# A change to a kernel

A Trainium2 kernel in raw Bass. Each change is traced through the code before it is run; then its result is given, and at the end why.

## The inputs

From the reference program:

~~~python
D_MODEL = 1024
BATCH = 1
SEQ = 256
DEPTH = 2
CTX_LEN = 256
GRID_W = 64
N_MIXERS = 4
Q_BLOCK = 128
ROPE_THETA = 10000.0
NORM_EPS = 1e-6
N_MOD = 9
D_FF = 2816
NEG_INF = -1e30
DA_QK_DIM = 64
DA_HEADS = D_MODEL // (2 * DA_QK_DIM)
DA_V_DIM = 2 * DA_QK_DIM
DA_QKV = 2 * DA_HEADS * 2 * DA_QK_DIM + DA_HEADS * DA_V_DIM
GA_HEAD_DIM = 128
GA_HEADS = D_MODEL // GA_HEAD_DIM
GA_KV_HEADS = 2
MLA_HEADS = 16
MLA_Q_RANK = 256
MLA_KV_RANK = 128
MLA_NOPE_DIM = 64
MLA_ROPE_DIM = 32
MLA_V_DIM = 64
SWA_HEAD_DIM = 64
SWA_HEADS = D_MODEL // SWA_HEAD_DIM
SWA_KV_HEADS = 2
WINDOW = 128
BAND = Q_BLOCK + 2 * WINDOW
DEPTH_2 = 1
HEAD_DIM = 64
DSA_GROUPS = ((128, 1), (512, 4), (2048, 16))
DSA_HEADS_PER_GROUP = 4
DSA_HEADS = DSA_HEADS_PER_GROUP * len(DSA_GROUPS)
MOBA_HEADS = 8
MOBA_BLOCK = 256
MOBA_TOPK = 3
MOBA_Q_CHUNK = 64
D_FF_2 = ((8 * D_MODEL // 3 + 127) // 128) * 128
DSA_WIDTH = DSA_HEADS * HEAD_DIM
MOBA_WIDTH = MOBA_HEADS * HEAD_DIM
EPS = 1e-6
NEG = -1e30
def setup_inputs(seed=0):
    out = dict(first_inputs(seed))
    for name, value in second_inputs(seed + 1).items():
        if name != "x":
            out[name + "_2"] = value
    return out
def setup_inputs(seed=0):
    import zlib
    import numpy as np
    out = dict(_drawn_inputs(seed))
    spreads = {}
    factors = {'da_subln': 4.321,
     'ga_q_norm': 8.0,
     'ga_k_norm': 8.0,
     'norm_ffn1_2': 8.0,
     'norm_mix_2': 8.0,
     'norm_ffn2_2': 23.447,
     'norm_final_2': 8.123}
    for name, (base, spread) in spreads.items():
        noise = np.random.default_rng([zlib.crc32(name.encode()), seed]).standard_normal(out[name].shape)
        drawn = base * np.exp(spread * noise) if base else spread * noise
        out[name] = __import__('jax').numpy.asarray(drawn.astype(out[name].dtype))
    for name, factor in factors.items():
        out[name] = (out[name] * factor).astype(out[name].dtype)
    return out
~~~

## The kernel

This version passes the check below. Parts that the changes do not touch are left out, as marked.

~~~python
import numpy as np
import concourse.bass as bass
import concourse.mybir as mybir
D = 1024
CH = D // 128
CTX, SEQ = 256, 256
TOK = CTX + SEQ
FULL, LAT = slice(0, TOK), slice(CTX, TOK)
DFF = 2816
FCH = DFF // 128
EPS = 1e-6
MASKED = -1e30
GRID_W = 64
THETA = 10000.0
RING = 6
AHEAD = 4
# ... lines 17 to 22 stand in the diff
DSA_GROUPS = ((128, 1), (512, 4), (2048, 16))
DSA_HPG = 4
MOBA_HEADS, HEAD64 = 8, 64
LAMBDA_INIT = 0.2
MODS = 9 * CH
ADA_SLOTS = 4
ADA_FIRST = 2 * CH
ADA_FREE = 4
ADA_OUT = (3, 3, 3, 3, 2, 2)
COL = {}
_at = 0
for _name, _n in (("norm_g", 2 * 6 * CH), ("norm2", 4 * CH), ("subln", 1), ("qnorm", 1), ("knorm", 1),
                  ("slopes", 20), ("lambda", 4 * DA_QK), ("ada_b", 2 * MODS)):
    COL[_name] = _at
    _at += _n
NCOL = _at
TAB = {"ident": 0, "rot": 128, "da_cos": 256, "da_sin": 512, "ga_cos": 768, "ga_sin": 1024}
NTAB = 1280
DIST = {("dsa", 0): 0, ("dsa", 1): 384, ("moba", 0): 1152, ("moba", 1): 1280}
NDIST = 1536
def halves(tok):
    return [LAT, slice(0, CTX)] if tok == FULL else [LAT]
def sub_blocks():
    spec = [("ffn", FULL, FULL, 0, 0), ("da", FULL, FULL, 0, 1), ("ffn", FULL, FULL, 0, 2),
            ("ffn", FULL, FULL, 1, 0), ("ga", FULL, LAT, 1, 1), ("ffn", LAT, LAT, 1, 2),
            ("ffn", LAT, LAT, None, 0), ("b2", LAT, LAT, None, 1), ("ffn", LAT, LAT, None, 2)]
    ada, at = {}, ADA_FIRST
# ... lines 50 to 55 left out
    body_tiles = {"ffn": 2 * FCH, "da": 3 * DA_HEADS, "ga": 2 * GA_KV + GA_HEADS, "b2": 30 + 3 * CH}
    out, t, f, norms, sums, gated, pieces, added = [], 0, 0, 0, 0, 0, 0, 0
    for n, (kind, tok_in, tok_out, layer, part) in enumerate(spec):
        b = {"n": n, "kind": kind, "tok": tok_in, "tok_out": tok_out, "layer": layer, "part": part,
             "t_body": t, "t_out": t + body_tiles[kind], "f": f, "ada": ada.get(n, (0, 0, 0)),
             "np": norms - 2, "up": norms, "rp": sums, "gp": gated, "pc": pieces, "ac": added, "split": tok_out == FULL,
             "raw": tok_in == LAT, "shifted": kind == "ffn" and tok_in == LAT and layer is not None,
             "vp": sum(len(halves(x["tok"])) for x in out if not x["raw"]), "rn": sum(x["raw"] and x["kind"] == "ffn" for x in out),
# ... lines 64 to 66 left out
        if layer is not None:
            gated += len(halves(tok_out))
            pieces += len(b["pieces"])
            added += len(b["pieces"]) - (not b["split"])
        b["out_tiles"] = 3 * CH if kind == "ffn" else CH
        t = b["t_out"] + b["out_tiles"]
        f += kind == "ffn"
        out.append(b)
    cols = [TW] * t
    for b in out:
        if b["kind"] == "ffn":
            cols[b["t_out"]:b["t_out"] + 3 * CH] = [128 * (k1 - k0) for k0, k1 in out_parts("ffn")] * CH
# ... lines 79 to 81 left out
def out_pieces(kind, tok):
    if tok == LAT:
        return [(j, LAT, {"ffn": 4 + j % 2, "b2": j % 2, "ga": (0, 1, 4, 5)[j % 4]}[kind]) for j in range(CH)]
    if kind == "ffn":
        tail = [(j, half) for half in halves(FULL) for j in range(6, CH)]
        return [(j, FULL, 4 + j % 2) for j in range(6)] + [(j, half, (4, 5, 0, 1)[i]) for i, (j, half) in enumerate(tail)]
    return [(2, LAT, 4), (3, LAT, 5), (0, FULL, 0), (1, FULL, 1)] + [(j, LAT, 4 + j % 2) for j in range(4, CH)] \
        + [(j, slice(0, CTX), (0, 1, 4, 5)[(j - 2) % 4]) for j in range(2, CH)]
def out_parts(kind):
    return [(0, 8), (8, 15), (15, 22)] if kind == "ffn" else [(0, 8)]
# ... lines 92 to 95 left out
def mixer_plan(kind, t0):
# ... lines 97 to 102 left out
    if kind == "da":
        for h in range(DA_HEADS):
# ... lines 105 to 107 left out
            sets.append({"s": h, "items": items, "q": items[:1], "k": items[1:2], "v": items[2:],
                         "units": [{"qt": qt, "keys": TOK if qt >= 2 else CTX, "ocol": qt * 128} for qt in tiles]})
# ... lines 110 to 128 left out
    for st in sets:
# ... lines 130 to 134 left out
        if kind == "da" and st["s"] == DA_HEADS - 1:
            st["outs"] = [{"s": st["s"], "tok": LAT, "after": U - 3}, {"s": st["s"], "tok": slice(0, CTX), "after": U - 1}]
# ... lines 137 to 169 left out
    def add_T(u):
        u["blocks"] = [(g, kt) for g in range(len(u["set"]["v"])) for kt in range(u["tiles"])]
        u["turns"] = []
        for a in range(0, len(u["blocks"]), 4):
            u["turns"].append(turns)
            add("T", (u, a, min(a + 4, len(u["blocks"]))))
        u["turn"] = turns - 1
    def add_part(part):
        nonlocal clock
        add("proj", part)
        clock += 1
        it, _, k1 = part
        if k1 == CH:
# ... lines 183 to 210 left out
    first = every[:3 if kind == "ga" else 4]
    begun = set(it["idx"] for it in first)
    add("first", first)
    clock += 16
    for it in first:
        if it["norm"] or it["rope"] or it["what"] == "v":
            pending.append(("ss" if it["norm"] else "rot" if it["rope"] else "vtr", it, clock))
    stream = [(it, k, k + 2) for it in every[len(first):] for k in range(0, CH, 2)]
    lead = stream[:LEAD[kind]] if kind != "b2" else parts(0)
    stream = stream[len(lead):]
    for part in lead:
        begun.add(part[0]["idx"])
        add_part(part)
# ... lines 224 to 228 left out
        last = sets[-1]["s"]
# ... lines 230 to 237 left out
    for U in range(len(units) + LAG):
# ... lines 239 to 257 left out
        for part in mine[:third]:
            add_part(part)
# ... lines 260 to 266 left out
        for part in mine[third:2 * third]:
            add_part(part)
# ... lines 269 to 286 left out
        for part in mine[2 * third:]:
            add_part(part)
# ... lines 289 to 294 left out
    return order, idx, len(first)
def build(nc, A):
# ... lines 297 to 307 left out
    MISC0 = RING0 + 2 * RING * TW * 4
# ... lines 309 to 322 left out
    final = take("final", [CH, SEQ])
    take, _ = region(GU0)
    gu_hi, gu_lo = take("gu_hi", [FCH, TOK], F32R), take("gu_lo", [FCH, TOK], F32R)
# ... lines 326 to 348 left out
    rope_a, rope_b = take("rope_a", [SEQ]), take("rope_b", [SEQ])
# ... lines 350 to 355 left out
    y_hi, y_lo = take("y_hi", [6, SEQ], F32R), take("y_lo", [6, SEQ], F32R)
    mg_hi, mg_lo = take("mg_hi", [CH, SEQ], F32R), take("mg_lo", [CH, SEQ], F32R)
# ... lines 358 to 360 left out
    take, _ = region(MIX0 - (2 * SEQ + 2 * 768 + 2 * 768 + 2048) * 4)
    sig_a, sig_b = take("sig_a", [2, SEQ]), take("sig_b", [2, SEQ])
    take, _ = region(RING0)
    w_raw, w_hi = take("w_raw", [RING, TW]), take("w_hi", [RING, TW], F32R)
    take, _ = region(RING0)
    w_lo = take("w_lo", [RING, TW], F32R)
# ... lines 367 to 379 left out
    small = take("small", [16])
    assert at[0] <= nc.sbuf_usable_end, at[0] - nc.sbuf_usable_end
    psum = nc.alloc_psum_tensor("psum", [128, 8, 512], F32)
    PVB, SUMS, RSTD = 2, 6, 7
    ITEM_BANKS = (2, 3, 4, 5)
    PAIR_BANKS = (2, 4, 0)
    TURN = (3, 7)
    ident, rot = tab[:, 0:128], tab[:, 128:256]
    eps = small[:, 0:1]
    neg_lam = small[:, 1:2]
    sem = nc.alloc_semaphore
    raw_landed = [sem(f"raw_landed{i}") for i in range(RING)]
    ada_landed = [sem(f"ada_landed{i}") for i in range(ADA_SLOTS)]
    hi_ready, lo_ready, tile_used = sem("hi_ready"), sem("lo_ready"), sem("tile_used")
    cond_in, tables_in, consts_in, dist_in = sem("cond_in"), sem("tables_in"), sem("consts_in"), sem("dist_in")
    h_in = [sem("h_low_in"), sem("h_high_in")]
    set_up = sem("set_up")
    silu_c_ready, ada_dot, m_done, coefs = sem("silu_c_ready"), sem("ada_dot"), sem("m_done"), sem("coefs")
    silu_t_ready, scale_step = sem("silu_t_ready"), sem("scale_step")
    scale_in, shift_in = [sem(f"scale_in{c}") for c in range(CH)], [sem(f"shift_in{c}") for c in range(CH)]
    first_sq, first_sum, first_rstd = sem("first_sq"), sem("first_sum"), sem("first_rstd")
    shift_sum, shift_ready = sem("shift_sum"), sem("shift_ready")
    lam_sum, lam_exp, lam_ready, lam_step = sem("lam_sum"), sem("lam_exp"), sem("lam_ready"), sem("lam_step")
    h_ready, hsq_ready, hacc_ready, hss_ready = sem("h_ready"), sem("hsq_ready"), sem("hacc_ready"), sem("hss_ready")
    lat_done = sem("lat_done")
    ln_done, rstd_h_ready, rstd_y_ready = sem("ln_done"), sem("rstd_h_ready"), sem("rstd_y_ready")
    shift_hi, shift_lo, bias_in = sem("shift_hi"), sem("shift_lo"), sem("bias_in")
# ... lines 407 to 412 stand in the diff
    out_ready, out_done = sem("out_ready"), sem("out_done")
    MS = {}
    for kind in ("da", "ga", "b2"):
        MS[kind] = {name: sem(f"{kind}_{name}") for name in (
            "proj_evac", "turn_ready", "turn_free0", "turn_free1", "rs_ready", "normed", "qk_ready", "s_ready", "biased",
            "max_part", "max_ready", "exp_done", "recip", "comb_part", "pc_ready", "pv_ready", "osq_ready",
            "o_evac", "on_ready", "ohi_ready", "olo_ready")}
    sig_ready, gate_part, gate_sum, mhi_ready, merged_ready = (sem("sig_ready"), sem("gate_part"), sem("gate_sum"),
                                                               sem("mhi_ready"), sem("merged_ready"))
    PAIR0, ADA0 = 2, 2
    def conds(b):
        if b["layer"] is None:
            return [(b["tok"], None)]
        both = [(slice(0, CTX), 2 * b["layer"] + 1), (LAT, 2 * b["layer"])]
        return [x for x in both if b["tok"] in (FULL, x[0])]
    def width(tok):
        return tok.stop - tok.start
    def ada_tile(phase, slot):
        if phase == "output":
            return ada_out[:, slot, :]
        return (ada_hi if slot < 2 else ada_lo)[:, slot % 2, :]
    def first_tile(n):
        return first_a[:, n, :] if n < 7 else first_b[:, n - 7, :]
    def u_count(b, p, c):
        return 2 * c + p + 1 if b["n"] == 0 else CH * (b["up"] + p) + c + 1
    def other(tok):
        return slice(0, CTX) if tok == LAT else LAT
    def v_count(b, p, c):
        return 2 * c + p + 1 if b["n"] == 0 else CH * (b["vp"] + p) + c + 1
    def norm_gain(b, m, c):
        if m is None:
            g = COL["norm2"] + b["part"] * CH + c
            return col[:, g:g + 1]
        return a_col[:, 3 * m + b["part"], c:c + 1]
    def gate_bank(j):
        return 2 * (j % 2)
    def branch_bank(j):
        return 4 + 2 * (j % 2)
    def raw_gain(b, c):
# ... lines 452 to 458 stand in the diff
        return mcol[:, m % 2, n:n + CH].rearrange("p (c o) -> p c o", o=1)
    def shift_of(b, m, c):
        n = MODS * b["layer"] + 3 * b["part"] * CH + c
        return mcol[:, m % 2, n:n + 1]
    def sq_of(c, tok):
        return sq[:, c % 2, tok]
    def tail_of(b, half):
        return [i for i, (_, tok, _) in enumerate(b["pieces"]) if tok == half]
    def summed(b, i):
        return b["ac"] + min(i + 1, len(b["pieces"]) - (not b["split"]))
    def two_halves(nb):
        return BLOCKS[nb["n"] - 1]["split"]
    def full_chunks(idx):
        return range(2 * (idx - 3), 2 * (idx - 2)) if 3 <= idx < 7 else ()
    def bank_before(b, i):
        return max((k for k in range(i) if b["pieces"][k][2] == b["pieces"][i][2]), default=None)
    def piece_end(b, i):
        j, tok, _ = b["pieces"][i]
        if b["split"] and tok == LAT:
            splits = [x for x in BLOCKS if x["split"] and x["n"] < b["n"]]
            return lat_done, sum(len(tail_of(x, LAT)) for x in splits) + tail_of(b, LAT).index(i) + 1
        parts = len(out_parts(b["kind"]))
        return tile_used, b["t_out"] + parts * (j + 1)
    LATE = {"ffn": {"m": 0, "v3": 1}, "da": {"r1": 0, "r4": 1, "m": 2, "v0": 3, "v2": 4, "v4": 5}}
    def late_piece(b, point):
        n = LATE[b["kind"]].get(point) if b["split"] else None
        return None if n is None else tail_of(b, halves(FULL)[1])[n]
# ... lines 486 to 490 left out
    plans = {b["kind"]: mixer_plan(b["kind"], b["t_body"]) for b in BLOCKS if b["kind"] != "ffn"}
    def place_of(it):
        room = TOK if it["tok"] == FULL else 3 * SEQ
        return it["par"] * room + it.get("place", it["g"]) * SEQ
    def item_stage(it):
        n = width(it["tok"])
        if it["what"] == "v":
            off = it["g"] * SEQ
# ... lines 499 to 501 left out
    def latents(it):
        off = place_of(it) + width(it["tok"]) - SEQ
        return (q_st if it["what"] == "q" else k_st)[:, off:off + SEQ]
# ... lines 505 to 513 left out
    def pv_bank(kind, s, tok=LAT):
# ... lines 515 to 531 left out
    def _(sp):
        sp.dma_start(silu_t[:, :, :], A["cond_t"]).then_inc(cond_in, 16)
        for i in range(2):
            c = slice(4 * i, 4 * i + 4)
# ... lines 536 to 540 left out
        def load(src, t):
            if t >= RING:
                sp.wait_ge(tile_used, t - RING + 1)
            sp.dma_start(w_raw[:, t % RING, 0:COLS[t]], src).then_inc(raw_landed[t % RING], 16)
# ... lines 545 to 550 left out
        for c in range(CH):
            sp.dma_start(first_tile(c), A["ada_w"][CH + c]).then_inc(scale_in[c], 16)
            sp.dma_start(first_tile(CH + c), A["ada_shift"][c]).then_inc(shift_in[c], 16)
            if c + 1 < RING:
                load(A["ffn_in0"][c + 1], c + 1)
        sp.dma_start(tab[:, :], A["tables"]).then_inc(tables_in, 16)
        for b in BLOCKS:
            t0 = b["t_body"]
            if b["kind"] == "ffn":
                first, body_steps, out_tiles = b["ada"]
                dram = A[f"ffn_in{b['f']}"]
                if t0:
                    load_whole(dram, t0, 0, RING)
                if body_steps and t0:
                    sp.wait_ge(tile_used, t0)
                for k in range(2 * body_steps):
                    for x in range(2):
                        load_ada("body", first + 2 * k + x, (2 * k + x) % ADA_SLOTS)
                    load_whole(dram, t0, min(RING + 2 * k, 2 * FCH), min(RING + 2 * k + 2, 2 * FCH))
                load_whole(dram, t0, min(RING + 4 * body_steps, 2 * FCH), 2 * FCH)
                first += 4 * body_steps
                for j in range(CH):
                    row = A[f"ffn_out{b['f']}"][j]
                    for n, (k0, k1) in enumerate(out_parts("ffn")):
                        load(row[:, k0 * 128:k1 * 128], b["t_out"] + 3 * j + n)
                    if out_tiles and j < len(ADA_OUT):
                        sp.wait_ge(tile_used, b["t_out"])
                        sp.wait_ge(m_done, first)
                        for x in range(sum(ADA_OUT[:j]), sum(ADA_OUT[:j + 1])):
                            load_ada("output", first + x, x % ADA_SLOTS)
            elif b["kind"] == "b2":
                load_whole(A["b2_qkv"], t0, 0, RING)
                sp.wait_ge(tile_used, t0)
                sp.dma_start(dist[:, :], A["dist"]).then_inc(dist_in, 16)
                load_whole(A["b2_qkv"], t0, RING, 30)
# ... lines 586 to 598 left out
    def _(pool):
        def rest(t):
            slot, cols = t % RING, COLS[t]
            pool.wait_ge(hi_ready, t + 1)
            step = TW // 4 if any(0 <= t - b["t_body"] < RING + b["raw"] for b in BLOCKS) else cols
            for a in range(0, cols, step):
                w = slice(a, a + step)
# ... lines 606 to 612 left out
    def _(act):
        logs = [0]
        scalar = nc.scalar
        def head(t):
            slot, cols = t % RING, COLS[t]
            act.wait_ge(raw_landed[slot], 16 * (t // RING + 1))
            scalar.activation(w_hi[:, slot, 0:cols], w_raw[:, slot, 0:cols], ACT.Copy).then_inc(hi_ready, 1)
        def tile_done(t):
            act.wait_ge(tile_used, t + 1)
# ... lines 622 to 651 left out
        def rstd_h(nb, p, tok):
            act.wait_ge(hss_ready, nb["np"] + p + 1)
            total, kept = psum[:, RSTD, tok], rstd[:, tok]
            out, log = (kept, total) if nb.get("raw") else (total, kept)
# ... lines 656 to 659 left out
        def u_high(nb, p, tok, c):
            if nb["raw"]:
# ... lines 662 to 697 left out
        def transition(b, nb):
            t0 = nb["t_body"] if nb["n"] < len(BLOCKS) else N_TILES
            def at(point):
# ... lines 701 to 703 left out
                if b["split"] and point in HEADS_AT:
                    heads_to(t0 + HEADS_AT[point])
            for p, tok in enumerate(halves(b["tok_out"])):
                if b["layer"] is not None:
                    rstd_y(b, p, tok)
                    for c in range(CH):
                        if nb.get("raw"):
# ... lines 711 to 716 left out
                if nb.get("raw"):
                    heads_to(t0 + 5)
                rstd_h(nb, p, tok)
                if nb["n"] < len(BLOCKS):
                    for c in range(CH if not nb["raw"] else 0):
# ... lines 722 to 725 left out
        def ffn_body(b):
            tok, f, t0 = b["tok"], b["f"], b["t_body"]
            scalar.preload_act_table_set(SILU_SET)
            for m in range(FCH):
                gate, up, j = t0 + 2 * m, t0 + 2 * m + 1, m % 2
                tile_done(gate)
                if b["raw"]:
                    act.wait_ge(gate_scaled, FCH * b["rn"] + m + 1)
                    if b["shifted"]:
                        act.wait_ge(bias_in, 2 * m + 1)
                    if b["shifted"]:
# ... lines 737 to 745 left out
                if b["raw"] and m == 0:
                    heads_to(t0 + 7)
            scalar.preload_act_table_set(EXP_SET)
        def output(b):
            parts, pieces = out_parts(b["kind"]), b["pieces"]
            t_end = b["t_out"] + b["out_tiles"]
            if b["split"]:
                mine = [i for i in range(len(pieces)) if i not in tail_of(b, halves(FULL)[1])]
                for i in mine:
                    j, tok, _ = pieces[i]
                    if tok == LAT:
                        if i == mine[-2 if b["kind"] == "ffn" else -4]:
# ... lines 758 to 768 left out
            if nb.get("shifted"):
                act.wait_ge(m_done, 2 * MODS)
                for x in range(CTX - SHIFT_COLS, CTX):
                    scalar.activation(u_hi[:, :, x:x + 1], shifts_of(nb), ACT.Copy).then_inc(shift_hi, 1)
            for i, (j, tok, _) in enumerate(pieces):
# ... lines 774 to 779 left out
                if b["layer"] is None:
                    if nb.get("raw"):
                        u_high(nb, 0, LAT, j)
                    square(nb, 0, LAT, j)
        def mixer(b):
# ... lines 785 to 788 left out
            normed, last_oss = 0, None
            ss_turn = {}
            def evacuate(x):
                tile_done(x["t"])
                if b["raw"] and x["idx"] < RAW_ITEMS:
                    for c in full_chunks(x["idx"]):
                        act.wait_ge(full_v, c + 1)
                        scalar.activation(u_hi[:, c, FULL_U], h[:, c % 4, FULL_U], ACT.Copy).then_inc(full_hi, 1)
                    refill(x["t"])
                    return
                if b["raw"] and x["idx"] == RAW_ITEMS:
# ... lines 800 to 812 left out
            for op, x, turn in order:
                if op == "first":
# ... lines 815 to 819 left out
                elif op == "ss":
                    act.wait_ge(S["turn_ready"], turn + 1)
                    if normed:
                        act.wait_ge(S["normed"], normed)
                    normed += 1
# ... lines 825 to 839 left out
                elif op == "T":
# ... lines 841 to 844 left out
                    if kind == "da" and u["set"]["s"] == DA_HEADS - 1:
                        heads_to(min(b["t_out"] + 4 + u["U"] - u["set"]["first_unit"], b["t_out"] + RING - 1))
                elif op == "O":
# ... lines 848 to 857 left out
                    else:
                        for j in range(2):
                            p = slice(64 * j, 64 * j + 64)
# ... lines 861 to 870 left out
        def gates(b):
            scalar.preload_act_table_set(SIG_SET)
            t0 = b["t_body"] + 30
            for j in range(CH):
                for n, sig in ((0, sig_a), (1, sig_b)):
                    tile_done(t0 + 3 * j + n)
                    scalar.activation(sig[:, j % 2, :], psum[:, gate_bank(j) + n, 0:SEQ], ACT.Sigmoid).then_inc(sig_ready, 1)
# ... lines 878 to 882 left out
        for b in BLOCKS:
            if b["kind"] == "ffn":
# ... lines 885 to 892 left out
    def _(dve):
        vec = nc.vector
# ... lines 895 to 934 left out
        def ada_finish(n0, n1):
            dve.wait_ge(m_done, n1)
            for layer in range(2):
                for part in range(3):
                    scale, gate = (MODS * layer + (3 * part + w) * CH for w in (1, 2))
                    pre = COL["norm_g"] + (6 * layer + 2 * part) * CH
                    post = pre + CH
                    for c in range(2):
                        n = 3 * (2 * layer + c) + part
# ... lines 944 to 947 left out
                        if n0 < gate + CH <= n1:
                            vec.scalar_tensor_tensor(out=g_col[:, n, :], in0=mcol[:, c, gate:gate + CH],
                                                     scalar=1.0 if part == 1 else 0.5, in1=col[:, post:post + CH],
# ... lines 951 to 967 left out
        def v_part(nb, p, tok, c, r=None):
# ... lines 969 to 972 left out
        def u_low(nb, p, tok, c):
            (_, m), = conds({**nb, "tok": tok})
            dve.wait_ge(uhi_ready, u_count(nb, p, c))
            if nb["raw"]:
# ... lines 977 to 992 left out
        def piece(b, i):
# ... lines 994 to 996 left out
            if b["split"] or i + 1 < len(b["pieces"]):
# ... lines 998 to 1000 left out
            for part, m in conds({**b, "tok": tok}):
                gate = g_col[:, 3 * m + b["part"], j:j + 1]
                last = vec.tensor_scalar(y[:, j, part], psum[:, bank, part], gate, None, ALU.mult)
            last.then_inc(y_evac, 1)
        def transition(b, nb):
# ... lines 1006 to 1009 left out
            for p, tok in enumerate(halves(b["tok_out"])):
                here = at if p == 0 else lambda point: None
                if b["layer"] is not None:
# ... lines 1013 to 1015 left out
                    for c in range(CH):
# ... lines 1017 to 1021 left out
                        if nb.get("raw") and c:
                            u_low(nb, p, tok, c - 1)
                        here(f"r{c}")
                    if nb.get("raw"):
# ... lines 1026 to 1029 left out
                if nb.get("raw"):
# ... lines 1031 to 1041 left out
            one_more, g = stat[:, 0, :], COL["norm_g"]
            bias = COL["ada_b"] + CH
            vec.tensor_scalar(one_more, col[:, bias:bias + CH], 1.0, None, ALU.add).then_inc(scale_step, 1)
            dve.wait_ge(scale_step, 1)
            dve.wait_ge(silu_c_ready, 1)
            for c in range(CH):
                dve.wait_ge(scale_in[c], 16)
                for i in range(2):
                    dot(first_tile(c), i, 2 * c + i, 0, ada_sum[:, c % 2, i:i + 1], 0)
                dve.wait_ge(ada_dot, 2 * c + 2 + ADA0)
                vec.tensor_scalar(a_col[:, 0:6:3, c:c + 1], ada_sum[:, c % 2, :].rearrange("p (c o) -> p c o", o=1),
                                  one_more[:, c:c + 1], col[:, g + c:g + c + 1], ALU.add, ALU.mult)\
                   .then_inc(scale_step, 1)
                dve.wait_ge(scale_step, c + 2)
                if c == 0:
                    dve.wait_ge(first_rstd, 1)
                for p, tok in enumerate(halves(FULL)):
                    v_part(b, p, tok, c, rstd)
                    if c:
                        u_low(b, p, tok, c - 1)
            for p, tok in enumerate(halves(FULL)):
                u_low(b, p, tok, CH - 1)
            dve.sem_inc(m_done, ADA_FIRST)
            dve.wait_ge(lam_exp, 1)
            vec.tensor_tensor(small[:, 6:7], small[:, 5:6], small[:, 4:5], ALU.subtract).then_inc(lam_step, 1)
            dve.wait_ge(lam_step, 1)
            vec.tensor_scalar(neg_lam, small[:, 6:7], -LAMBDA_INIT, None, ALU.add).then_inc(lam_ready, 1)
# ... lines 1069 to 1074 stand in the diff
                    for x in range(2):
                        slot = (2 * m + x) % ADA_SLOTS
                        ada_tile_in(n0 + 2 * m + x, slot)
                        ada(ada_tile("body", slot), n0 + 2 * m + x, SUMS)
                if m == 2 * first - 1:
                    ada_finish(n0, n0 + 4 * first)
                if b["raw"]:
                    if m == 0:
                        dve.wait_ge(rstd_h_ready, b["np"] + 1)
                    dve.wait_ge(tile_used, b["t_body"] + 2 * m + 1)
                    dve.wait_ge(gu_ready, FCH * f + m - 2 + 1 + PAIR0)
                    if b["shifted"]:
                        vec.tensor_copy(stat[:, m % 4, 0:1], psum[:, pair_bank(m), CTX - 1:CTX]).then_inc(bias_in, 1)
                    vec.tensor_tensor(s_up[:, j, tok], psum[:, pair_bank(m), tok], rstd[:, tok], ALU.mult)\
                       .then_inc(gate_scaled, 1)
                    dve.wait_ge(tile_used, b["t_body"] + 2 * m + 2)
                    up = psum[:, pair_bank(m) + 1, tok]
                    if b["shifted"]:
                        vec.tensor_copy(stat[:, m % 4, 1:2], psum[:, pair_bank(m) + 1, CTX - 1:CTX]).then_inc(bias_in, 1)
                    vec.tensor_tensor(up, up, rstd[:, tok], ALU.mult).then_inc(up_scaled, 1)
                    dve.wait_ge(up_scaled, FCH * b["rn"] + m + 1)
                dve.wait_ge(silu_ready, FCH * f + m + 1)
                dve.wait_ge(tile_used, b["t_body"] + 2 * m + 2)
                if b["shifted"]:
                    dve.wait_ge(bias_in, 2 * m + 2)
                    vec.scalar_tensor_tensor(out=s_up[:, j, tok], in0=psum[:, pair_bank(m) + 1, tok], scalar=stat[:, m % 4, 1:2],
                                             in1=s_up[:, j, tok], op0=ALU.add, op1=ALU.mult).then_inc(g_ready, 1)
# ... lines 1102 to 1105 left out
                vec.tensor_copy(gu_hi[:, m, tok], s_up[:, j, tok]).then_inc(ghi_ready, 1)
                dve.wait_ge(ghi_ready, FCH * f + m + 1)
                vec.tensor_tensor(gu_lo[:, m, tok], s_up[:, j, tok], gu_hi[:, m, tok].bitcast(F32), ALU.subtract)\
                   .then_inc(gu_ready, 1)
        def output(b):
            n, tok = b["n"], b["tok_out"]
            if b["layer"] is None:
                nb = BLOCKS[n + 1] if n + 1 < len(BLOCKS) else END
                weight = 1.0 if b["part"] == 1 else 0.5
                for i, (j, _, bank) in enumerate(b["pieces"]):
# ... lines 1116 to 1118 left out
                    if j:
                        hacc(nb, 0, LAT, j - 1)
                        if nb.get("raw"):
                            u_low(nb, 0, LAT, j - 1)
                if nb.get("raw"):
                    u_low(nb, 0, LAT, CH - 1)
                return
            if n + 1 < len(BLOCKS) and BLOCKS[n + 1]["shifted"]:
                dve.wait_ge(shift_hi, SHIFT_COLS)
                for x in range(CTX - SHIFT_COLS, CTX):
# ... lines 1129 to 1133 left out
            for i, (j, part, _) in enumerate(b["pieces"]):
                if b["split"] and i in tail_of(b, halves(FULL)[1]):
                    continue
                if b["ada"][2] and j < len(ADA_OUT) and part == FULL:
# ... lines 1138 to 1143 left out
        def mixer(b):
# ... lines 1145 to 1148 left out
            cos, sin = (tab[:, TAB[f"{kind}_{w}"]:TAB[f"{kind}_{w}"] + SEQ] if kind != "b2" else None for w in ("cos", "sin"))
# ... lines 1150 to 1171 left out
            def evacuate(it):
                dve.wait_ge(tile_used, it["t"] + 1)
                src = psum[:, item_bank(it, n_first), it["tok"]]
                s = HEAD64 ** -0.5 if it["what"] == "q" else 1.0
                vec.scalar_tensor_tensor(out=item_stage(it), in0=src, scalar=s, in1=rstd[:, it["tok"]],
                                         op0=ALU.mult, op1=ALU.mult).then_inc(S["proj_evac"], 1)
                for c in full_chunks(it["idx"] - 1):
                    full_low(c)
                for c in full_chunks(it["idx"]):
                    if c >= 4:
                        dve.wait_ge(full_lo, c - 3)
                    vec.scalar_tensor_tensor(out=h[:, c % 4, FULL_U], in0=h[:, c, LAT], scalar=raw_gain(b, c), in1=rstd[:, LAT],
                                             op0=ALU.mult, op1=ALU.mult).then_inc(full_v, 1)
            def full_low(c):
                dve.wait_ge(full_hi, c + 1)
                vec.tensor_tensor(u_lo[:, c, FULL_U], h[:, c % 4, FULL_U], u_hi[:, c, FULL_U].bitcast(F32), ALU.subtract)\
# ... lines 1188 to 1193 left out
            for op, x, turn in order:
                if op == "first" and b["raw"]:
# ... lines 1196 to 1198 left out
                elif op == "proj" and b["raw"]:
                    if x[2] == CH and x[0]["idx"] < RAW_ITEMS:
                        evacuate(x[0])
                elif op == "ss":
# ... lines 1203 to 1205 left out
                    vec.scalar_tensor_tensor(out=item_stage(x), in0=item_stage(x), scalar=gain, in1=rs[:, x["tok"]],
                                             op0=ALU.mult, op1=ALU.mult).then_inc(S["normed"], 1)
                elif op == "rot":
                    if x["norm"]:
                        dve.wait_ge(S["normed"], x["norm_n"])
# ... lines 1211 to 1214 left out
                    vec.tensor_tensor(rope_b[:, :], psum[:, TURN[turn % 2], 0:SEQ], sin, ALU.mult).then_inc(turn_freed(S, turn)[0], 1)
# ... lines 1216 to 1250 left out
                elif op == "O":
# ... lines 1252 to 1264 left out
                    else:
                        for j in range(2):
                            p = slice(64 * j, 64 * j + 64)
# ... lines 1268 to 1280 left out
        def gates(b):
            t0 = b["t_body"] + 30
            for j in range(CH):
                branch = [psum[:, branch_bank(j) + n, 0:SEQ] for n in range(2)]
                dve.wait_ge(sig_ready, 2 * j + 2)
                dve.wait_ge(tile_used, t0 + 3 * j + 3)
# ... lines 1287 to 1296 left out
        for b in BLOCKS:
            if b["kind"] == "ffn":
# ... lines 1299 to 1310 left out
    def _(pe):
        mm = nc.tensor.matmul
        pe.wait_ge(set_up, 2)
        def blocks(slot, out, moving, ks, first=0, start=True, stop=True, ready=None, rest_ready=None):
            for n, k in enumerate(ks):
                if ready is not None:
                    ready(k)
                w = slice((first + n) * 128, (first + n + 1) * 128)
                x_hi, x_lo = moving(k)
                mm(out, w_hi[:, slot, w], x_hi, start=start and n == 0, stop=False)
                mm(out, w_lo[:, slot, w], x_hi, start=False, stop=False)
                if rest_ready is not None:
                    rest_ready(k)
                last = mm(out, w_hi[:, slot, w], x_lo, start=False, stop=stop and n == len(ks) - 1)
            return last
        def split(t):
            pe.wait_ge(lo_ready, t + 1)
            return t % RING
        def y_sum(b, p):
# ... lines 1330 to 1334 left out
            if b["split"]:
# ... lines 1336 to 1342 left out
        def h_sum(nb, p, tok=None):
# ... lines 1344 to 1352 left out
        def normed(tok):
            return lambda k: (u_hi[:, k, tok], u_lo[:, k, tok])
# ... lines 1355 to 1360 left out
        def first_phase(b, tiles, extra=()):
            before = BLOCKS[b["n"] - 1] if b["n"] else None
            split = before is not None and before["split"]
            parts = halves(b["tok"])
            waited = set()
            def run(p, t, bank, ks):
# ... lines 1367 to 1369 left out
                half = columns_of(b, parts[p])
                return blocks(t % RING, psum[:, bank, half], normed(half), ks, first=ks[0], start=ks[0] == 0,
# ... lines 1372 to 1374 left out
                    full = [i for i, (_, _, tok) in enumerate(tiles) if tok == b["tok"]]
                    return len(tiles) - n if n == full[-1] else 1
                return 0
            def done(last, count):
                if count:
                    last.then_inc(tile_used, count)
            if before is not None and before["layer"] is None and b["raw"]:
                for a, e in ((0, 2), (2, 4)):
                    for k in range(CH):
                        for t, bank, _ in tiles[a:e]:
                            last = run(0, t, bank, [k])
                            if k == CH - 1:
                                last.then_inc(tile_used, 1)
# ... lines 1388 to 1390 left out
            for a, e in ((0, 2), (2, 4)):
                if a and split:
# ... lines 1393 to 1396 left out
                if split and a == 0 and before["kind"] == "ffn":
                    y_sum(before, 1)
            for k in range(2, CH):
                if split and before["kind"] == "da" and k == 4:
# ... lines 1401 to 1407 left out
            for n, (t, bank, _) in enumerate(extra):
                if split and n == 0:
                    pe.wait_ge(y_evac, before["pc"] + len(before["pieces"]))
                run(0, t, bank, range(CH))
                if split and n == 0:
                    h_sum(b, 1)
            if split and not extra:
# ... lines 1415 to 1417 left out
            full = [(n, t, bank) for n, (t, bank, tok) in enumerate(tiles) if tok == b["tok"]]
# ... lines 1419 to 1423 left out
            for t, bank, _ in extra:
                run(1, t, bank, range(CH)).then_inc(tile_used, 1)
        def start_phase(b, tiles):
# ... lines 1427 to 1439 left out
            def run(t, bank, tok, k):
                if k == 0:
                    pe.wait_ge(lo_ready, t + 1)
                last = blocks(t % RING, psum[:, bank, tok], normed(tok), [k], first=k, start=k == 0, stop=k == CH - 1,
                              **u_chunk(b, 1))
                if k == CH - 1:
                    last.then_inc(tile_used, 1)
# ... lines 1447 to 1455 left out
                if k + 1 < CH:
                    shift(k + 1)
                for tile in tiles:
                    run(*tile, k)
        def ffn_body(b):
            tok, t0 = b["tok"], b["t_body"]
            tiles = [(t0 + n, pair_bank(n // 2) + n % 2, tok) for n in range(6)]
            if b["n"] == 0:
                start_phase(b, tiles[:4])
            elif tok == FULL:
                first_phase(b, tiles[:4], tiles[4:])
            else:
                if b["shifted"]:
                    pe.wait_ge(shift_hi, SHIFT_COLS)
                    pe.wait_ge(shift_lo, SHIFT_COLS)
                first_phase(b, tiles[:4])
                if b["raw"] and BLOCKS[b["n"] - 1]["layer"] is not None:
                    h_sum(b, 0, LAT)
            for m in range(3 if tok == FULL and b["n"] else 2, FCH):
                pe.wait_ge(g_ready, FCH * b["f"] + m)
                for n in range(2):
                    wide = columns_of(b, tok)
                    blocks(split(t0 + 2 * m + n), psum[:, pair_bank(m) + n, wide], normed(wide), range(CH)).then_inc(tile_used, 1)
            pe.wait_ge(g_ready, FCH * b["f"] + 20 + PAIR0)
        def output(b):
            n = b["n"]
            parts = out_parts(b["kind"])
# ... lines 1483 to 1488 stand in the diff
            else:
                ready = lambda k: pe.wait_ge(MS[b["kind"]]["olo_ready"], k + 1)
                if b["kind"] == "da":
                    ctx_ready = lambda k: pe.wait_ge(MS["da"]["olo_ready"], k + 2)
                moving = lambda tok: lambda k: (o_hi[:, k, tok], o_lo[:, k, tok])
            late = tail_of(b, halves(FULL)[1]) if b["split"] else []
# ... lines 1495 to 1500 stand in the diff
                    if b["layer"] is None:
                        pe.wait_ge(h_ready, CH * b["rp"] + prev + 1)
                    else:
                        pe.wait_ge(y_evac, b["pc"] + prev + 1)
                for p, (k0, k1) in enumerate(parts):
                    t = b["t_out"] + len(parts) * j + p
                    ends = p == len(parts) - 1
                    if early:
                        last = blocks(t % RING, psum[:, bank, tok], moving(tok), [CH - 1], first=CH - 1, start=False,
                                      ready=ctx_ready if tok == FULL else ready)
                    else:
                        slot, at = split(t), k0
                        for hook, run in ((y_hook, lambda: y_sum(b, 0)), (h_hook, lambda: h_sum(BLOCKS[n + 1], 0))):
                            if hook and i in late and hook[0] == late.index(i) and k0 < hook[1] < k1:
                                blocks(slot, psum[:, bank, tok], moving(tok), range(at, hook[1]), first=at - k0,
                                       start=at == 0, stop=False)
                                at = hook[1]
                                run()
                        if b["kind"] == "da" and i == 0:
                            blocks(slot, psum[:, bank, tok], moving(tok), range(0, 4), stop=False, ready=ready)
                            at = 4
                            oss(next(x for x in plans["da"][0][::-1] if x[0] == "oss"))
                        last = blocks(slot, psum[:, bank, tok], moving(tok), range(at, k1), first=at - k0,
                                      start=at == 0, stop=ends, ready=None if i else ready)
                    if not (b["split"] and tok == LAT):
                        last.then_inc(tile_used, 1)
                    elif ends:
                        last.then_inc(lat_done, 1)
        def mixer(b):
# ... lines 1530 to 1545 left out
            for op, x, turn in order:
                if op == "first":
                    first_phase(b, [(it["t"], item_bank(it, n_first), it["tok"]) for it in x])
                elif op == "proj":
                    x, k0, k1 = x
                    if x["idx"] >= n_first + 2 and k0 == 0:
                        pe.wait_ge(S["proj_evac"], x["idx"] - 1)
                    slot = split(x["t"]) if k0 == 0 else x["t"] % RING
                    moving = normed(x["tok"])
                    if b["raw"] and x["idx"] >= RAW_ITEMS:
                        moving = normed(FULL_U)
                        if x["idx"] == RAW_ITEMS and k0 == 0:
                            pe.wait_ge(full_hi, CH)
                            pe.wait_ge(full_lo, CH)
                    last = blocks(slot, psum[:, item_bank(x, n_first), x["tok"]], moving, range(k0, k1), first=k0,
                                  start=k0 == 0, stop=k1 == CH)
                    if k1 == CH:
                        last.then_inc(tile_used, 1)
# ... lines 1564 to 1568 left out
                elif op == "rot":
                    if x["norm"]:
                        pe.wait_ge(S["normed"], x["norm_n"])
# ... lines 1572 to 1574 left out
                    mm(psum[:, TURN[turn % 2], 0:SEQ], rot, latents(x), start=True, stop=True).then_inc(S["turn_ready"], 1)
# ... lines 1576 to 1583 left out
                elif op == "S":
# ... lines 1585 to 1598 left out
                    if kind == "ga":
                        q = latents(st["q"][0])[:, x["qt"] * 128 - CTX:x["qt"] * 128 - CTX + 128]
                        k0 = place_of(st["k"][0])
                        last = mm(out, q, k_st[:, k0:k0 + n], start=True, stop=True)
                    elif kind == "da":
                        for m in range(2):
                            rows = slice(64 * m, 64 * m + 64)
                            q0, k0 = place_of(st["q"][0]) + x["qt"] * 128, place_of(st["k"][0])
                            last = mm(out[:, m, :], q_st[rows, q0:q0 + 128], k_st[rows, k0:k0 + n], start=True, stop=True)
                    else:
                        rows = slice(64 * x["j"], 64 * x["j"] + 64)
                        for g in range(len(st["v"])):
                            q0, k0 = place_of(st["q"][g]) + x["qt"] * 128, place_of(st["k"][g])
                            last = mm(out[:, g * n:g * n + n], q_st[rows, q0:q0 + 128], k_st[rows, k0:k0 + n],
# ... lines 1613 to 1619 left out
                        last = nc.tensor.transpose(psum[:, TURN[turn % 2], (n - a) * 128:(n - a + 1) * 128],
                                                   pcomb[:, u["U"] % 2, n * 128:(n + 1) * 128], ident)
                    last.then_inc(S["turn_ready"], 1)
                elif op == "PV":
                    st, U = x["set"], x["U"]
                    done = x["turns"] + [it["turn"] for it in st["v"]]
                    for bank in range(2):
                        if any(n % 2 == bank for n in done):
                            pe.wait_ge(*turn_freed(S, max(n for n in done if n % 2 == bank)))
                    if U == st["first_unit"] and st["s"]:
                        if kind == "ga":
                            if st["s"] > 1:
                                pe.wait_ge(S["olo_ready"], st["s"] - 1)
                        elif kind == "da":
                            pe.wait_ge(S["o_evac"], st["s"])
                            pe.wait_ge(S["osq_ready"], st["s"])
                        else:
                            pe.wait_ge(S["olo_ready"], st["s"])
                    for n, (g, kt) in enumerate(x["blocks"]):
                        half = FULL if kind != "da" else LAT if x["qt"] >= 2 else slice(0, CTX)
                        last = mm(psum[:, pv_bank(kind, st["s"], half), x["ocol"]:x["ocol"] + 128], v_tile(st["v"][g], kt),
                                  probT[:, U % 2, n * 128:(n + 1) * 128], start=n == 0, stop=n == len(x["blocks"]) - 1)
                    last.then_inc(S["pv_ready"], 1)
                elif op == "early":
                    d, k0, k1 = x
                    if d + k0 == 0:
# ... lines 1646 to 1652 stand in the diff
                    else:
                        t = b["t_out"] + d
                        pe.wait_ge(S["olo_ready"], k1)
                        tok = b["tok_out"]
                        bank = next(bank for j, _, bank in b["pieces"] if j == d)
                        blocks(t % RING if k0 else split(t), psum[:, bank, tok],
                               lambda k: (o_hi[:, k, tok], o_lo[:, k, tok]), range(k0, k1), first=k0, start=k0 == 0, stop=False)
                elif op == "oss":
                    if x["n"] < DA_HEADS:
                        oss((op, x, turn))
        def oss(entry):
            _, x, turn = entry
            S, tok = MS["da"], x["tok"]
            pe.wait_ge(S["osq_ready"], x["n"] + 1)
            pe.wait_ge(*turn_freed(S, turn - 2))
            mm(psum[:, TURN[turn % 2], tok], ones[:, :], o_sq[:, tok], start=True, stop=True).then_inc(S["turn_ready"], 1)
        def gates(b):
            t0 = b["t_body"] + 30
            branch = lambda k: (y_hi[:, k, :], y_lo[:, k, :])
            def chunk(j, early=False):
                out = [psum[:, branch_bank(j) + n, 0:SEQ] for n in range(2)]
                if early:
                    ready = lambda k: pe.wait_ge(MS["b2"]["olo_ready"], k + 1)
                    pe.wait_ge(MS["b2"]["biased"], sum(len(x["set"]["v"]) for op, x, _ in plans["b2"][0] if op == "S"))
                    slot = split(t0 + 2)
                    blocks(slot, out[0], branch, range(0, 2), ready=ready)
                    blocks(slot, out[1], branch, range(2, 6), first=2, ready=ready).then_inc(tile_used, 1)
                    return
# ... lines 1681 to 1687 stand in the diff
            for j in range(CH):
                chunk(j, early=j == 0)
        for b in BLOCKS:
            if b["kind"] == "ffn":
                ffn_body(b)
            else:
                mixer(b)
                if b["kind"] == "b2":
                    gates(b)
            output(b)
            if not b["split"]:
                if b["layer"] is not None:
                    y_sum(b, 0)
                    keep_clock(PVB)
                nb = BLOCKS[b["n"] + 1] if b["n"] + 1 < len(BLOCKS) else END
                if not nb.get("raw"):
                    h_sum(nb, 0)
                    keep_clock(PVB)
    block_cm.__exit__(None, None, None)
def _tiles(w):
    k, m = w.shape
    return np.ascontiguousarray(w.reshape(k // 128, 128, m // 128, 128).transpose(2, 1, 0, 3).reshape(m // 128, 128, k))
def _columns(v):
    return v.reshape(-1, CH, 128).transpose(2, 0, 1).reshape(128, -1)
def _tables():
    f32 = np.float32
    ident = np.eye(128, dtype=f32)
# ... lines 1715 to 1718 left out
    def rope(dim):
        n = dim // 4
        pos = np.arange(SEQ)
# ... lines 1722 to 1727 left out
    qp, kp = np.arange(SEQ)[:, None], np.arange(SEQ)[None, :]
# ... lines 1729 to 1743 left out
def kernel(**inputs):
# ... lines 1745 to 1761 left out
    win += [np.concatenate([I[f"ffn{n}_gate_2"][0], I[f"ffn{n}_up_2"][0]], axis=1) for n in (1, 2)]
# ... lines 1763 to 1782 left out
    A["out"] = nc.dram_tensor("out", [128, CH, SEQ], mybir.dt.float32, kind="ExternalOutput").ap()
# ... lines 1784 to 1786 left out
    return np.ascontiguousarray(got.transpose(2, 1, 0).reshape(1, SEQ, D))
~~~

## The check

Each version is built for the chip and then run in the instruction-level simulator with its race detector on. The run must end, and the outputs must be finite and agree with the reference within bounds. A version can fail by a data race, a semaphore race, a deadlock, NaN or inf, wrong values, a read of memory that it has not written, or a refusal by the build. The simulator fills memory that was never written with NaN and refuses most reads of bytes that still belong to an earlier tile.

## Change 1, to the kernel above

~~~diff
--- before.py
+++ after.py
@@ -17,6 +17,7 @@
 SHIFT_COLS = 2
 RAW_ITEMS = 9
 FULL_U = slice(0, 256)
+GATE_U = slice(0, 256 + SHIFT_COLS)
 TW = 1024
 DA_HEADS, DA_QK = 8, 64
 GA_HEADS, GA_KV, GA_DIM = 8, 2, 128
@@ -407,6 +408,7 @@
     full_v, full_hi, full_lo = sem("full_v"), sem("full_hi"), sem("full_lo")
     v1_ready, uhi_ready, ulo_ready = sem("v1_ready"), sem("uhi_ready"), sem("ulo_ready")
     gate_scaled, up_scaled = sem("gate_scaled"), sem("up_scaled")
+    gu_edge = sem("gu_edge")
     silu_ready, g_ready, ghi_ready, gu_ready = sem("silu_ready"), sem("g_ready"), sem("ghi_ready"), sem("gu_ready")
     y_evac, ysq_ready, yacc_ready, yss_ready = sem("y_evac"), sem("ysq_ready"), sem("yacc_ready"), sem("yss_ready")
     sqsum_zero, ymul_ready = sem("sqsum_zero"), sem("ymul_ready")
@@ -452,7 +454,7 @@
         (_, m), = conds({**b, "tok": LAT})
         return norm_gain(b, m, c)
     def columns_of(b, tok):
-        return slice(tok.start - SHIFT_COLS, tok.stop) if b["shifted"] else tok
+        return slice(tok.start - SHIFT_COLS, tok.stop) if b["raw"] and b["kind"] == "ffn" else tok
     def shifts_of(b):
         n = MODS * b["layer"] + 3 * b["part"] * CH
         (_, m), = conds(b)
@@ -1069,6 +1071,9 @@
         def ffn_body(b):
             tok, f = b["tok"], b["f"]
             n0, first, _ = b["ada"]
+            if b["shifted"]:
+                for part in (gu_hi, gu_lo):
+                    vec.memset(part[:, :, CTX - SHIFT_COLS:CTX].bitcast(F32), 0.0).then_inc(gu_edge, 1)
             for m in range(FCH):
                 j = m % 2
                 if m < 2 * first:
@@ -1483,6 +1488,8 @@
             if b["kind"] == "ffn":
                 ready = lambda k: pe.wait_ge(gu_ready, FCH * b["f"] + k + 1 + PAIR0)
                 moving = lambda tok: lambda k: (gu_hi[:, k, tok], gu_lo[:, k, tok])
+                if b["raw"]:
+                    pe.wait_ge(gu_edge, 2)
             elif b["kind"] == "b2":
                 ready = lambda k: pe.wait_ge(merged_ready, max(k, CH - 2) + 1 + PAIR0)
                 moving = lambda tok: lambda k: (mg_hi[:, k, :], mg_lo[:, k, :])
@@ -1495,6 +1502,8 @@
             y_hook = {"ffn": (0, 3), "da": (0, 3)}.get(b["kind"])
             h_hook = {"ffn": (1, 11), "da": (4, 6)}.get(b["kind"])
             for i, (j, tok, bank) in enumerate(b["pieces"]):
+                if b["raw"] and b["kind"] == "ffn":
+                    tok = columns_of(b, tok)
                 early = b["kind"] in ("da", "ga") and j < 2
                 prev = bank_before(b, i)
                 if prev is not None:
@@ -1646,7 +1655,7 @@
                         pe.wait_ge(S["proj_evac"], n_items)
                     if kind == "b2":
                         t = b["t_body"] + 30 + d
-                        last = blocks(t % RING if k0 else split(t), psum[:, d, 0:SEQ], normed(FULL_U), range(k0, k1), first=k0,
+                        last = blocks(t % RING if k0 else split(t), psum[:, d, GATE_U], normed(GATE_U), range(k0, k1), first=k0,
                                       start=k0 == 0, stop=k1 == CH)
                         if k1 == CH:
                             last.then_inc(tile_used, 1)
@@ -1681,7 +1690,7 @@
                 pe.wait_ge(merged_ready, j + 1)
                 for n in range(2):
                     t = t0 + 3 * j + n
-                    blocks(split(t), psum[:, gate_bank(j) + n, 0:SEQ], normed(FULL_U), range(CH)).then_inc(tile_used, 1)
+                    blocks(split(t), psum[:, gate_bank(j) + n, GATE_U], normed(GATE_U), range(CH)).then_inc(tile_used, 1)
                 slot = split(t0 + 3 * j + 2)
                 blocks(slot, out[0], branch, range(0, 2))
                 blocks(slot, out[1], branch, range(2, 6), first=2).then_inc(tile_used, 1)
~~~

### Trace

1. The hunks, in order.
- H1: new constant `GATE_U = slice(0, 258)`.
- H2: new semaphore `gu_edge`.
- H3: `columns_of` widens by 2 columns for every raw ffn block, not only shifted ones. It touches `u_hi`, `u_lo` and the pair banks in `first_phase` and `ffn_body`.
- H4: VectorE `ffn_body`, shifted block only: two memsets of `gu_hi`/`gu_lo[:, :, 254:256]` through an F32 bitcast, each adding 1 to `gu_edge`.
- H5: PE `output` waits `gu_edge >= 2` in raw ffn blocks.
- H6: PE `output` widens `tok` to 254:512 in raw ffn blocks. It touches `gu_hi`, `gu_lo` and banks 4 and 5.
- H7: the b2 "early" gate matmul writes `psum[:, d, 0:258]` and reads `u_hi`/`u_lo[:, k, 0:258]`.
- H8: the same widening in `gates`, banks `gate_bank(j) + n`.

2. Block flags from `spec`. `raw` is `tok_in == LAT`: blocks 5 (ffn, layer 1, part 2), 6 (ffn, None), 7 (b2) and 8 (ffn, None). `shifted` needs ffn, LAT and a layer, so only block 5 has it. H4 runs once. H3, H5 and H6 act on blocks 5, 6 and 8; H3 is new for 6 and 8.

3. H2, H4, H5: can the wait hang or be met ambiguously? `gu_edge` gets exactly two increments of 1, both at the head of VectorE's `ffn_body` for block 5. The memsets have no wait in front of them. The PE waits for 2 in the outputs of blocks 5, 6 and 8, and the value stays at 2. The threshold equals the total, so only both increments meet it. There is no cycle.

4. H4: are the memsets ordered against earlier users of those bytes? `gu_hi` lies in `region(GU0)`. The last ffn reader of columns 254:256 is block 3's output on the PE. VectorE has since evacuated block 3 and block 4 pieces behind PE semaphores, and matmuls complete in program order (the Trainium skill, "TensorE: Matmul & The Clock Gate"). The mixer buffers (`o_hi`, `o_lo`, `q_st`, `pcomb`) may alias this region; those `take` lines are left out. Any PE reads of them in block 4 precede `y_sum` of block 4, which VectorE's transition depends on before it reaches `ffn_body`. VectorE neighbours: the later `tensor_copy(gu_hi[:, m, tok], ...)` uses `tok` = 256:512, disjoint from 254:256. No race is visible.

5. H4: is the operand legal? The write is 4-byte SBUF, shape [128, 22, 2], aligned, on VectorE, and the engine allows that. The point in question is the dtype. `gu_hi` and `gu_lo` are F32R tensors read as the moving operand of a matmul. Every printed producer of an F32R matmul operand writes through the F32R handle: `tensor_copy(gu_hi...)`, `tensor_tensor(gu_lo...)`, `activation(u_hi...)`. The printed `.bitcast(F32)` uses are all on inputs. H4 is the first printed write through an F32 view whose bytes then feed an F32R matmul, via H6. The Trainium skill does not say whether the build accepts that. It remains an open risk of refusal that the printed lines neither prove nor close.

6. H6 in block 5. Pieces are `(j, LAT, 4 + j % 2)`. After widening, the output is `psum[:, 4 or 5, 254:512]`, 258 fp32 inside one 512-column bank. The first matmul has `start=at == 0`. The moving operand is `gu[:, k, 254:512]`: columns 254:256 are the zeros ordered by `gu_edge`, and 256:512 is ordered by `gu_ready`. Below the change, `tok == FULL` is false as before. `b["split"] and tok == LAT` is false because `split` is false, so `tile_used` is still incremented on each part. `late` is empty, so the hooks stay off. Evacuation reads `psum[:, bank, part]` with LAT only, so the extra columns are dropped.

7. H3 in block 6. `u_hi`/`u_lo[:, k, 254:256]` hold the shift columns written for block 5 (`shift_hi`, `shift_lo`), which the PE waited on in block 5. They are written under the same names and finite. The results land in pair-bank columns 254:256, and VectorE reads column `CTX - 1` only `if b["shifted"]`. `psum[:, RSTD]` is bank 7, which the pair banks (2, 4, 0 and +1) do not touch. Nothing changes for the outputs.

8. H6 in block 6. No instruction between block 5's memsets and block 6's output belongs to a mixer, so `gu[:, k, 254:256]` still holds zeros under its own name. This read is covered.

9. H7, H8 in block 7. `u[:, k, 0:256]` is the full normalised copy, written under `full_hi`/`full_lo`. Columns 256:258 are the raw LAT values written for block 7's projections, which the PE has already read. The next writers of the LAT columns are `u_high(nb, 0, LAT, j)` and `u_low` in block 7's output. They follow PE output pieces, which come after all `gates` matmuls. The output 0:258 fits in a bank. The sigmoid reads `0:SEQ`. Banks 0 to 3 are the same banks as before, under the same waits.

10. H3 in block 8. `u[:, k, 254:256]` now holds FULL_U data from block 7, and the PE waited `full_hi`, `full_lo >= CH` there. It is written, ordered and finite, and the extra PSUM columns are unread.

11. H6 in block 8: who wrote `gu[:, k, 254:256]` under that name? After block 3, only H4, in block 5; block 8 is not shifted and has no memset. Between them runs the b2 mixer, which writes `y_hi`, `y_lo`, `mg_hi`, `mg_lo`, `sig_a`, `sig_b`, `dist`, `q_st` and others. Do those share bytes with `gu`? Size per partition: `gu_hi` + `gu_lo` = 2 × 22 × 512 × 4 = 90,112 B. The ring is 2 × 6 × 1024 × 4 = 49,152 B. The [8, 512] tensors `h`, `u_hi` and `u_lo` take 16,384 B each, 49,152 B. The sum is 188,416 B, before `tab` (5,120 B), `col`, `rstd` and `s_up`. The Trainium skill, "SBUF — State Buffer", gives about 208 KiB usable, 212,992 B. About 19 KiB remains after `tab`, while `y_hi`, `y_lo`, `mg_hi` and `mg_lo` alone need 12,288 + 16,384 B. The mixer buffers must therefore overlay ffn-only space, and `gu` is the only large space idle during a mixer. `sp.wait_ge(tile_used, t0)` before the `dist` load also fits an overlay.

12. Following it. The exact offsets are left out. The edge bytes recur every 2,048 B at offset 1,016 across 90 KB, in 44 places. Any dense mixer buffer of 2 KiB or more inside the region covers at least one of them. In block 8, VectorE rewrites only columns 256:512 of each chunk, so those edge bytes stay as b2's buffers left them. The first output piece of block 8 reads `gu_hi[:, k, 254:512]` for k = 0 to 21 and meets bytes last written under another name. The simulator refuses such a read. The earlier blocks did not face this, since every read `gu` column was rewritten just before use.

13. Weighing. The semaphore count, the PSUM banks and the `u` reads close. Two risks remain. The F32-view memset into F32R data would be met first, at the build, but no printed line or skill rule establishes it. The stale read in block 8 follows on every schedule once the overlay holds, and the byte sum makes the overlay nearly forced. If ownership were not tracked for these overlaid tensors, the stray columns would be discarded and the version would pass. The forecast is a refused read of `gu[:, k, 254:256]` in block 8's output.

Verdict before the run: it reads memory that it has not written, or goes out of bounds (chance of passing: 33 in 100).

### Result

The version read memory that it had not written, or went out of bounds.

~~~text
RuntimeError: Attempt to read data for sbuf tensor gu_hi_54 (id: 11) accessed memory that's potentially conflicting with
  - q_st_64 (line 313, 
~~~

## Trying a fix

Steps 11 and 12 found this fault. The cut message names `gu_hi_54` as the tensor read and `q_st_64` as the conflicting one, which points to block 8's widened `output`. The zeros must be rewritten under `gu_hi` and `gu_lo` in every raw ffn block, with a matching count.

~~~diff
--- before.py
+++ after.py
@@ -1072,5 +1072,5 @@
             tok, f = b["tok"], b["f"]
             n0, first, _ = b["ada"]
-            if b["shifted"]:
+            if b["raw"]:
                 for part in (gu_hi, gu_lo):
                     vec.memset(part[:, :, CTX - SHIFT_COLS:CTX].bitcast(F32), 0.0).then_inc(gu_edge, 1)
@@ -1490,5 +1490,5 @@
                 moving = lambda tok: lambda k: (gu_hi[:, k, tok], gu_lo[:, k, tok])
                 if b["raw"]:
-                    pe.wait_ge(gu_edge, 2)
+                    pe.wait_ge(gu_edge, 2 * (b["rn"] + 1))
             elif b["kind"] == "b2":
                 ready = lambda k: pe.wait_ge(merged_ready, max(k, CH - 2) + 1 + PAIR0)
~~~

Blocks 5, 6 and 8 have `rn` 0, 1 and 2, so the waits become 2, 4 and 6, which equal the running totals of `gu_edge`. Each memset follows VectorE's evacuation of the previous block's pieces, hence the matmuls that read the overlaid buffers. No space is added. The remaining risk is a left-out ScalarE access to those buffers that is not ordered before the earlier memset, or a later fault that the refused read hid. Chance of passing: 84 in 100.

The patched version passed the check.

The pass confirms that the patch cures the fault for the check; it was not run on a chip. The cause's "must be rewritten under `gu_hi` and `gu_lo` in every raw ffn block" is too wide: block 6 would still find block 5's zeros, so its memsets and its wait for 4 are work and order that the fault did not need. The widened reads all stay. No run tested either hunk alone. The printed lines show no use of the edge columns' products in blocks 6 and 8, so the added zeros serve the check there and no result that those lines show; the evacuation lines of those blocks are left out.

## Why change 1 failed

The rule is the simulator's: most reads are refused where the bytes still belong to another tensor. Before the change, PE `output` read `gu_hi[:, k, tok]` with `tok` = 256:512 in the raw ffns, the same columns that VectorE's `tensor_copy(gu_hi[:, m, tok], ...)` fills in that block, behind `gu_ready`. The overlay with the mixer buffers therefore never showed.

A chip would likely be unharmed (not run): a moving column feeds only its own output column, and in block 8 the printed lines show no reader of PSUM columns 254:256, though the evacuation lines are left out.

On a chip. Only the checker objects to this; by the code and the pages no harm to the result on a chip follows (not run).

The trace in hindsight. Step 11 decided it, and its sum holds: 90,112 + 49,152 + 49,152 = 188,416.

Step 4 holds: before the memsets, block 3's output is the last ffn reader of columns 254:256. Step 12 is false in "every read `gu` column was rewritten just before use": block 6 reads edge columns that were last written in block 5, as step 8 says, and it is spared because no mixer runs in between.

The overlay in steps 11 and 12 rested on left-out `take` lines and on guessed shapes for `h`, `u_hi` and `u_lo`; the message confirms that the overlay exists. Step 5's doubt is settled for the build: the patched version keeps the bitcast memset and passes.

To carry over. When a matmul's read of an overlaid SBUF tensor is widened, check that the added columns are rewritten under that name after every other user of their bytes, before each read that the widening reaches. The condition on the write must cover each read that follows such a user, and where the write repeats, the wait must count the repeats, unless another wait already orders each read after its write.
